# A change to a kernel

A Trainium2 kernel in raw Bass. Each change is traced through the code before it is run; then its result is given, and at the end why.

## The inputs

From the reference program:

~~~python
D_MODEL = 2048
BATCH = 1
SEQ = 256
DEPTH = 2
CHUNK = 64
N_META = 16
N_MIXERS = 2
N_S5_LAYERS = (DEPTH + 1) // 2
N_ATT_LAYERS = DEPTH // 2
EPS = 1e-6
S5_WIDTH = D_MODEL // 2
S5_GROUP = 16
S5_GROUPS = S5_WIDTH // S5_GROUP
S5_STATE = 64
DT_MIN = 1e-3
DT_MAX = 1e-1
HEAD_DIM = 64
N_HEADS = D_MODEL // HEAD_DIM
N_KV = N_HEADS // 8
GQA = N_HEADS // N_KV
Q_WIDTH = N_HEADS * HEAD_DIM
KV_WIDTH = N_KV * HEAD_DIM
WINDOW = 128
WINDOW_CHUNKS = WINDOW // CHUNK
REL_BUCKETS = 32
REL_MAX_DIST = 128
D_FF = 4 * D_MODEL
kernel_name = "hybrid_s5_swa_sink_streaming_trunk"
~~~

The reference program's inputs, by name, type and shape:

~~~text
x: float32 [1, 256, 2048]
meta_tokens: float32 [16, 2048]
norm_mix_gain: float32 [2, 2048]
norm_mlp_gain: float32 [2, 2048]
s5_w_in: float32 [1, 2048, 1024]
s5_log_dt: float32 [1, 64]
s5_a_re: float32 [1, 64, 64]
s5_a_im: float32 [1, 64, 64]
s5_b_re: float32 [1, 64, 64, 16]
s5_b_im: float32 [1, 64, 64, 16]
s5_c_re: float32 [1, 64, 16, 64]
s5_c_im: float32 [1, 64, 16, 64]
s5_d: float32 [1, 1024]
s5_w_glu: float32 [1, 1024, 1024]
s5_b_glu: float32 [1, 1024]
s5_w_out: float32 [1, 1024, 2048]
attn_w_qkv: float32 [1, 2048, 2560]
attn_q_gain: float32 [1, 64]
attn_k_gain: float32 [1, 64]
attn_sinks: float32 [1, 32]
attn_w_o: float32 [1, 2048, 2048]
rel_bias_table: float32 [32, 32]
mlp_w1: float32 [2, 2048, 8192]
mlp_w2: float32 [2, 8192, 2048]
~~~

## The kernel

This version passes the check below. Parts that the changes do not touch are left out, as marked.

~~~python
import math
from contextlib import ExitStack
import numpy as np
import concourse.bass as bass
from concourse import mybir
F32, F32R, I32 = mybir.dt.float32, mybir.dt.float32r, mybir.dt.int32
ACT, ALU, AX = mybir.ActivationFunctionType, mybir.AluOpType, mybir.AxisListType
D, NMETA, SEQ = 2048, 16, 256
L = NMETA + SEQ
KT = D // 128
EPS = 1e-6
WIDTH, GROUPS, GCH, STATE = D // 2, 64, 16, 64
CT = WIDTH // 128
PAIRS = GROUPS // 2
# ... lines 15 to 41 left out
V_GAIN, V_D, V_BGLU, V_QG, V_KG, NVEC = 0, 64, 72, 80, 81, 82
# ... lines 43 to 64 left out
def trunk(nc, x, meta, g_mix, g_mlp, w_in, log_dt, a_re, a_im, b_re, b_im, c_re, c_im, d_skip,
# ... lines 66 to 69 left out
    def sem(name):
        if name not in sems:
            sems[name] = ctx.enter_context(nc.semaphore(name))
        return sems[name]
    def sb(name, shape, dt=F32):
        return ctx.enter_context(nc.sbuf_tensor(name, shape, dt))
    def at(offset, name, shape, dt=F32):
        with ExitStack() as st:
            if offset:
                st.enter_context(nc.sbuf_tensor(f"below_{name}", [128, offset // 4], F32))
            return st.enter_context(nc.sbuf_tensor(name, shape, dt))
# ... lines 81 to 88 left out
    def view(ap, dims):
        return bass.AP(ap.tensor, ap.offset, [list(ap.ap[0])] + [list(d) for d in dims])
    with ctx:
        h = sb("h", [128, KT, L])
        raw = sb("raw", [128, RING, 2, 512])
        cst = sb("cst", [128, 6, 128])
        vecs = sb("vecs", [128, NVEC])
        hbglu = sb("hbglu", [128, 8])
        sinkb = sb("sinkb", [128, NH])
        var = sb("var", [128, L])
# ... lines 99 to 104 stand in the diff
        steps, mask8, mask16 = cst[:, 5, 0:25], cst[:, 5, 32:40], cst[:, 5, 40:56]
        HG, A0, AR, WS = 0, 34816, 52224, 139264
        whi = at(WS, "whi", [128, RING, 2, 512], F32R)
        wlo = at(WS + 16384, "wlo", [128, RING, 2, 512], F32R)
        hg_hi = at(HG, "hg_hi", [128, KT, L], F32R)
        hg_lo = at(HG + 17408, "hg_lo", [128, KT, L], F32R)
        a_hi = at(A0, "a_hi", [128, CT, L], F32R)
        a_lo = at(A0 + 8704, "a_lo", [128, CT, L], F32R)
        rbuf = at(AR, "rbuf", [128, 4, L])
        asq = at(AR + 4352, "asq", [128, 4, L])
        sqb = at(AR + 8704, "sqb", [128, 4, L])
        ssq = at(AR + 13056, "ssq", [128, 4, L])
        hg = at(HG, "hg", [128, KT, L])
        wb = at(HG + 17408, "wb", [128, CT, 2, 2, 128])
        gt = at(HG + 17408, "gt", [128, CT, 2, L], F32R)
# ... lines 120 to 126 stand in the diff
        braw = at(AR + 16384, "braw", [PAIRS, 2, 2 * STATE * GCH])
        bp = at(AR + 16384, "bp", [128, 2, 2, PAIRS * 32])
# ... lines 129 to 133 left out
        btmp = at(AR + 32768, "btmp", [128, 2, PAIRS, GCH])
        z = [at(A0 + 13056, "z0", [128, 2, 4 * CHUNKS]), at(AR + 37120, "z1", [128, 2, 4 * CHUNKS])]
        dssq = at(AR + 37120, "dssq", [128, 3, 128])
        biast = at(AR + 38656, "biast", [NH, NREL])
        oh = at(AR + 40000, "oh", [32, NREL])
        tbl = at(AR + 41344, "tbl", [32, NH])
        decay = [at(AR + 41472 + 2176 * k, f"decay{k}", [128, 4 * CHUNKS]) for k in range(2)]
# ... lines 141 to 159 stand in the diff
        bias_m = at(AR + 34816, "bias_m", [128, 2, NH, NMETA])
        qn = at(AR + 38912, "qn", [128, 4, SEQ])
        kk = at(AR + 43008, "kk", [128, NKV, 2, KEYS - 128 + CHUNK + SEQ])
        pnw = at(AR + 53760, "pnw", [128, HEADS, 128])
        pnm = at(AR + 57856, "pnm", [128, HEADS, NMETA])
# ... lines 165 to 169 left out
        vpad = at(AR + 67648, "vpad", [128, 2, NMETA + CHUNK + SEQ])
# ... lines 171 to 190 left out
        def load_half(sp, h0, i, src):
            if h0 >= RING:
                sp.wait_ge(sem("lo_split"), half(h0 - RING + 1, i))
            else:
                sp.wait_ge(sem("in_used"), N_IN - RING + h0 + 1)
            sp.dma_start(raw[:, h0 % RING, :, :], src).then_inc(s_raw[h0 % RING], 16)
        def split_hi(act, h0, i=None):
            k = h0 % RING
            n = 16 * ((N_IN + h0) // RING + 1)
            act.wait_ge(s_raw[k], n if i is None else n + 16 * (32 // RING) * i)
            if h0 >= RING:
                act.wait_ge(sem("half_used"), half(h0 - RING + 1, i))
            nc.scalar.activation(whi[:, k, :, :], raw[:, k, :, :], ACT.Copy).then_inc(sem("hi_split"), 1)
        def split_lo(dve, h0, i=None):
            k = h0 % RING
            dve.wait_ge(sem("hi_split"), half(h0 + 1, i))
            nc.vector.tensor_tensor(wlo[:, k, :, :], raw[:, k, :, :], whi[:, k, :, :],
                                    ALU.subtract).then_inc(sem("lo_split"), 1)
        def mm_half(pe, h0, i, bset, xh, xl, kt, cols, first, last, packed=False):
# ... lines 210 to 220 left out
        ALLT, REAL = slice(0, L), slice(NMETA, L)
        def mm_group(pe, h0, i, g0, gi, xh, xl, halves, cols, ready=None):
# ... lines 223 to 228 left out
        def norm_act(act, k, g, cols, written):
            act.wait_ge(*written)
            for t in range(4 * g, 4 * g + 4):
                last = nc.scalar.activation(gained[k][0][:, t, cols], h[:, t, cols], ACT.Copy,
                                            scale=vecs[:, V_GAIN + 16 * k + t:V_GAIN + 16 * k + t + 1])
# ... lines 234 to 236 left out
            nc.scalar.activation(sqb[:, :, cols], h[:, 4 * g:4 * g + 4, cols],
                                 ACT.Square).then_inc(sem("sq_ready"), 1)
# ... lines 239 to 249 left out
        def norm_pe(pe, k, bank, cols):
# ... lines 251 to 254 left out
            m.then_inc(sem("stat_ready"), 1)
        chain = [0]
        def link(ins):
            chain[0] += 1
            ins.then_inc(sem("dve_chain"), 1)
            nc.vector.wait_ge(sem("dve_chain"), chain[0])
        def newton(y, v, t):
            link(nc.vector.scalar_tensor_tensor(out=t, in0=v, scalar=-0.5, in1=y, op0=ALU.mult, op1=ALU.mult))
            link(nc.vector.tensor_tensor(t, t, y, ALU.mult))
            link(nc.vector.scalar_tensor_tensor(out=y, in0=t, scalar=1.5, in1=y, op0=ALU.add, op1=ALU.mult))
        def norm_var_dve(dve, k, cols):
            n = cols.stop - cols.start
            dve.wait_ge(sem("stat_ready"), k + 1)
# ... lines 268 to 283 stand in the diff
            h0, g0 = H + 32 * c, G + 6 * c
            atok = slice(0, cols.stop - cols.start)
            k = 1 + 2 * layer
            for g in range(2):
                def ready(j):
                    if c == 0 and g == 0 and j % 2 == 0:
                        pe.wait_ge(sem("hg_ready"), 4 * (k - 1) + j // 2 + 1)
                    if c == 0 and g == 0 and j == 6:
# ... lines 292 to 298 stand in the diff
                    if g == 0 and j % 2 == 0:
                        pe.wait_ge(sem("a_ready"), 16 * layer + 2 * c + j // 2 + 1)
                mm_group(pe, h0 + 16 + 4 * g, None, g0 + 2 + g, None, a_hi, a_lo, 4, atok, ready)
        def mm_wide(pe, h0, bset, kt, first, last):
            pe.wait_ge(sem("lo_split"), h0 + 1)
            k = h0 % RING
            for n in range(4):
                for t in range(2):
                    cols = slice(128 * n, 128 * n + 128)
# ... lines 308 to 312 left out
        def mlp1_pe(pe, c):
            h0, g0 = H_MLP1 + 32 * c, G_MLP1 + 6 * c
            for g in range(2):
                def ready(j):
                    if c == 0 and g == 0 and j % 2 == 0:
                        pe.wait_ge(sem("hg_ready"), 8 + j // 2 + 1)
                    if c == 0 and g == 0 and j == 6:
# ... lines 320 to 326 stand in the diff
                    mm_wide(pe, h0 + 8 * g + j, (g0 + g) % 2, 2 * j, j == 0, j == 7)
            for kk_, (g, j) in enumerate(W2_ORDER):
# ... lines 329 to 331 left out
                if j == 0 and c == 0:
                    for tb in range(2):
                        for t in range(4):
                            nc.tensor.matmul(acc[:, bank + tb, 128 * t:128 * t + 128],
                                             h[:, 4 * g + t, NMETA + 128 * tb:NMETA + 128 * tb + 128], ident,
# ... lines 337 to 397 left out
        def bias_load(eng, k):
# ... lines 399 to 403 left out
            else:
                pr, par = (k - 2) // 2, k % 2
                first = REL0 - NMETA - CHUNK * (2 * pr + par + 1) + 1
                eng.dma_start(bias_m[64 * par:64 * par + 64, pr, :, :],
                              bass.AP(bd.tensor, first, [[1, 64], [NREL, NH], [1, NMETA]])).then_inc(sem("bias_landed"), 16)
        def mlp_act(act, H, G, layer, c, i, cols, last_chunk):
            h0, g0 = (H + 32 * c, G + 6 * c) if i is None else (H, G)
            n = cols.stop - cols.start
            for j in range(32):
# ... lines 413 to 417 left out
                if layer == 0 and c == 0 and i is None and j in BIAS_AFTER:
                    if j == BIAS_AFTER[0]:
                        act.wait_ge(sem("bias_stored"), 16)
                        act.wait_ge(sem("g_ready"), CT)
                    bias_load(act, BIAS_AFTER.index(j))
                if ends in (0, 1):
                    cnt = 16 * layer + ends + (2 * c if i is None else 2 * i)
                    if layer:
# ... lines 426 to 428 left out
                        nc.scalar.activation(rbuf[:, :, 0:n], acc[:, low:low + 4, n:2 * n],
                                             ACT.Copy).then_inc(sem("low_part"), 1)
# ... lines 431 to 433 left out
                    nc.scalar.activation(asq[:, :, 0:n], rbuf[:, :, 0:n], ACT.Square).then_inc(sem("a_sq_ready"), 1)
                    act.wait_ge(sem("a_sq_ready"), cnt + 1)
                    nc.scalar.activation(a_hi[:, 4 * ends:4 * ends + 4, 0:n], asq[:, :, 0:n],
                                         ACT.Copy).then_inc(sem("a_hi_ready"), 1)
                if last_chunk and ends is not None and ends >= 2 and layer == 0:
                    norm_act(act, 2, ends - 2, ALLT, (sem("group_out"), g0 + ends + 1))
# ... lines 440 to 448 left out
        def _(sp):
            sp.dma_start(prow[:, 0, :], a_re[0].rearrange("(q g) p -> q (g p)", g=2)).then_inc(sem("par_landed"), 16)
            sp.dma_start(prow[:, 1, :], a_im[0].rearrange("(q g) p -> q (g p)", g=2)).then_inc(sem("par_landed"), 16)
            sp.dma_start(dtrow[:, :], log_dt[0].rearrange("(q g) -> q g", g=2)).then_inc(sem("par_landed"), 16)
            def x_block(b):
                for tb in range(2):
                    sp.dma_start(xs[:, tb, 512 * b:512 * b + 512],
                                 x[0, 128 * tb:128 * tb + 128, 512 * b:512 * b + 512]).then_inc(sem(f"x_landed{b}"), 16)
            def in_weights(k):
                g, j = k // 4, k % 4
                if k >= RING:
# ... lines 460 to 477 stand in the diff
                for g in range(n_groups):
                    for j in range(halves):
                        src = w[256 * j:256 * j + 256, col0 + 512 * g:col0 + 512 * g + 512]
                        load_half(sp, h0 + halves * g + j, None, src.rearrange("(t p) n -> p t n", p=128))
            def stream_mlp(H, layer):
                with sp.Fori(0, 8) as c:
                    for g in range(2):
                        for j in range(8):
                            src = w1[layer, 256 * j:256 * j + 256, bass.ds(c * 1024 + 512 * g, 512)]
                            load_half(sp, H + 8 * g + j, c, src.rearrange("(t p) n -> p t n", p=128))
# ... lines 488 to 493 left out
            stream(H_QKV, w_qkv[0], 1, 8, D)
            stream(H_QKV + 8, w_qkv[0], 4, 8)
            for k, (g, j) in enumerate(WO_ORDER):
                src = w_o[0, 256 * j:256 * j + 256, 512 * g:512 * g + 512]
                load_half(sp, H_WO + k, None, src.rearrange("(t p) n -> p t n", p=128))
            stream_mlp(H_MLP1, 1)
            for g in range(4):
                sp.wait_ge(sem("group_out"), G_MLP1 + 44 + g + 1)
                sp.dma_start(out[0].rearrange("(b p) n -> p b n", p=128)[:, :, 512 * g:512 * g + 512],
                             out_rows[:, :, 512 * g:512 * g + 512]).then_inc(sem("out_landed"), 16)
            sp.wait_ge(sem("out_landed"), 4 * 16)
# ... lines 505 to 510 stand in the diff
                m = tr(acc[:, 6, PAIRS * k:PAIRS * (k + 1)], prow[:, k, :], ident[0:PAIRS, 0:PAIRS])
            m.then_inc(sem("par_tr"), 1)
            pe.wait_ge(sem("gain_landed"), 16)
            tr(acc[:, 7, 0:KT], vrow[0:KT, :], ident[0:KT, 0:KT]).then_inc(sem("gain_tr"), 1)
            def x_unit(n):
                if n == 0:
                    pe.wait_ge(sem("ms_landed"), 16)
                if n % 2 == 0:
                    pe.wait_ge(sem(f"x_landed{n // 2}"), 32)
                if n >= 2:
                    pe.wait_ge(sem("x_out"), n - 1)
                for t in range(2):
                    k, bank = 2 * n + t, 2 + 2 * (n % 2) + t
                    tr(acc[:, bank, 0:NMETA], ms[:, 128 * k:128 * k + 128], ident[0:NMETA, 0:NMETA])
                    for tb in range(2):
                        m = tr(acc[:, bank, NMETA + 128 * tb:NMETA + 128 * tb + 128],
                               xs[:, tb, 128 * k:128 * k + 128], ident)
                m.then_inc(sem("x_tr"), 1)
            def b_turn(part):
                pe.wait_ge(sem("b_landed"), 32)
                pe.wait_ge(*((sem("par_out"), 1), (sem("gain_out"), 1))[part])
# ... lines 532 to 535 left out
            def c_turn(part):
                pe.wait_ge(sem(f"c_landed{part}"), 16 * 8)
# ... lines 538 to 542 left out
            def in_half(g, j):
                k = 4 * g + j
                if g == 0:
                    pe.wait_ge(sem("hg0_ready"), 2 * j + 2)
                if g == 1 and j == 0:
                    pe.wait_ge(sem("bc_ready"), 1)
                if g == 2 and j == 0:
                    pe.wait_ge(sem("kd_ready"), 1)
                if g == 3 and j == 0:
                    pe.wait_ge(sem("u_out"), 3)
                pe.wait_ge(s_raw[k % RING], 16 * (k // RING + 1))
                for n in range(2):
                    for t in range(4):
# ... lines 556 to 566 stand in the diff
            x_unit(6)
            x_unit(7)
# ... lines 569 to 594 stand in the diff
                pe.wait_ge(sem("bp_ready"), k // 2 + 1)
                for i in range(CT):
                    m = tr(acc[:, 2 + 2 * (k % 2) + i // 4, 128 * (i % 4):128 * (i % 4) + 128],
                           bp[:, k // 2, k % 2, 128 * i:128 * i + 128], ident)
# ... lines 599 to 601 left out
            in_half(1, 1)
            wb_turn(2)
            wb_turn(3)
            in_half(1, 2)
# ... lines 606 to 634 left out
            def s5_out(i):
# ... lines 636 to 647 left out
                pe.wait_ge(*((sem("zc_ready"), i + 1) if i < CT - 1 else (sem("zc_last"), 1)))
# ... lines 649 to 656 left out
            def glu_part(j, n0):
                pe.wait_ge(sem("g_ready"), 2 * j + 2)
                pe.wait_ge(sem("lo_split"), H_GLU + j + 1)
                if j == 0:
                    pe.wait_ge(*((sem("v_read"), CT) if n0 else (sem("u_out"), 4)))
                k = (H_GLU + j) % RING
                for n in range(n0, n0 + 2):
                    for t in range(2):
                        for p, (w, xx) in enumerate(((whi, g_hi), (whi, g_lo), (wlo, g_hi))):
                            m = nc.tensor.matmul(acc[:, n, 0:L], w[:, k, t, 128 * n:128 * n + 128], xx[:, 2 * j + t, :],
                                                 start=j == 0 and t == 0 and p == 0, stop=j == 3 and t == 1 and p == 2)
                if n0:
                    m.then_inc(sem("half_used"), 1)
            s5_in(0)
            responses()
# ... lines 672 to 678 stand in the diff
                for g, j in beside[i]:
                    in_half(g, j)
                if i >= 5:
                    glu_part(i - 5, 0)
# ... lines 683 to 693 stand in the diff
                def ready(j):
                    if g == 0 and j % 2 == 0:
                        pe.wait_ge(sem("z_ready"), j // 2 + 1)
                mm_group(pe, H_OUT + 4 * g, None, G_OUT + g, None, a_hi, a_lo, 4, ALLT, ready)
            for c in range(8):
                mlp_pe(pe, H_MLP0, G_MLP0, 0, c, ALLT)
# ... lines 700 to 739 left out
            def turn_probs(s):
# ... lines 741 to 748 left out
                tr(acc[:, 6, 128:256], pnm[:, :, :].rearrange("p a b -> p (a b)"),
                   ident).then_inc(sem("t_ready"), 1)
# ... lines 751 to 767 left out
            def attend(n, j):
# ... lines 769 to 778 left out
                    turn_probs(2 * n + 1)
                if j == 7 and n == NKV - 1:
# ... lines 781 to 787 stand in the diff
                    pe.wait_ge(sem("group_out"), G_QKV + g)
                if g == 2:
                    pe.wait_ge(sem("kv_read"), 1)
                def ready(j):
                    if g == 0 and j % 2 == 0:
                        pe.wait_ge(sem("hg_ready"), 4 + j // 2 + 1)
                    if g == 0 and j == 6:
                        pe.wait_ge(sem("group_out"), G_QKV)
                        norm_pe(pe, 2, STAT_BANK[2], ALLT)
# ... lines 797 to 807 left out
            for k, (g, j) in enumerate(WO_ORDER):
# ... lines 809 to 817 left out
                mm_half(pe, H_WO + k, None, WO_BANK[g], o_hi, o_lo, 2 * j, slice(0, SEQ), j == 0, j == 7, True)
# ... lines 819 to 821 left out
                mlp1_pe(pe, c)
        @block.scalar
# ... lines 824 to 832 stand in the diff
                b = 2 + 2 * (n % 2)
                for t in range(2):
                    op = nc.scalar.activation(hg[:, 2 * n + t, :], acc[:, b + t, 0:L], ACT.Copy,
                                              scale=vecs[:, 2 * n + t:2 * n + t + 1])
                op.then_inc(sem("hg0_ready"), 1)
                nc.scalar.activation(h[:, 2 * n:2 * n + 2, :], acc[:, b:b + 2, 0:L], ACT.Copy).then_inc(sem("x_out"), 1)
            def turns(src, dst_half, dst_full, ready, done):
                act.wait_ge(sem(ready), 1)
                nc.scalar.activation(dst_full, src, ACT.Sin, scale=SIN_FULL)
                nc.scalar.activation(dst_half, src, ACT.Sin, scale=SIN_FULL / 2).then_inc(sem(done), 1)
            def spread(dst, src, ready, n, done):
                act.wait_ge(sem(ready), n)
                for g in range(2):
                    ps = slice(64 * g, 64 * g + 64)
                    op = nc.scalar.activation(dst[ps, :, :].rearrange("p k (q g c) -> p k q g c", g=2, c=GCH)[:, :, :, g, :],
                                              src[ps, :, :, :], ACT.Copy)
                op.then_inc(sem(done), 1)
# ... lines 850 to 878 stand in the diff
                    act.wait_ge(sem("scan_ready"), i - 1)
                for a in range(4):
                    op = nc.scalar.activation(decay[i % 2][:, CHUNKS * a + 1:CHUNKS * (a + 1)], view(ones[:, 0:1], [[0, CHUNKS - 1]]), ACT.Copy,
                                              scale=prm[:, MAGT, 4 * i + a:4 * i + a + 1])
                op.then_inc(sem("decay_ready"), 1)
            def chunk_angles(k):
# ... lines 885 to 887 left out
                nc.scalar.activation(sinb[:, q, :], cosb[:, q, :], ACT.Sin, scale=SIN_FULL, bias=phase[:, 0:1])
                nc.scalar.activation(cosb[:, q, :], cosb[:, q, :], ACT.Abs, bias=phase[:, 1:2]).then_inc(sem("angle_abs"), 1)
                act.wait_ge(sem("angle_abs"), k + 1)
                nc.scalar.activation(cosb[:, q, :], cosb[:, q, :], ACT.Sin, scale=SIN_FULL,
                                     bias=phase[:, 2:3]).then_inc(sem("cos_ready"), 1)
            def wb_out(k):
                act.wait_ge(sem("wb_tr"), k + 1)
                b = 2 + 2 * (k % 2)
                nc.scalar.activation(wb[:, :, k // 2, k % 2, :],
                                     acc[:, b:b + 2, :].rearrange("p b (t n) -> p (b t) n", t=4),
# ... lines 898 to 903 stand in the diff
                                                  acc[:, 0:2, :].rearrange("p k (i q c) -> p k i q c", i=CT, c=GCH)[:, :, :, q, :],
                                                  ACT.Copy, scale=mask8[:, 2 * q + g:2 * q + g + 1])
# ... lines 906 to 916 left out
            for power in range(2):
# ... lines 918 to 925 stand in the diff
                nc.scalar.activation(thb[:, :, :], tb[:, :, :], ACT.Tanh, scale=math.sqrt(2 / math.pi)).then_inc(sem("th_ready"), 1)
# ... lines 927 to 933 stand in the diff
            for j in range(8):
                split_hi(act, H_GLU + j + RING)
                if j % 4 == 3:
# ... lines 937 to 940 left out
                    for n in range(4):
                        last = nc.scalar.activation(rbuf[:, n, :], acc[:, 4 * ((G_GLU + g) % 2) + n, 0:L], ACT.Tanh,
                                                    scale=0.5, bias=hbglu[:, 4 * g + n:4 * g + n + 1])
                    last.then_inc(sem("glu_tanh"), 1)
                    act.wait_ge(sem("group_out"), G_GLU + g + 1)
                    nc.scalar.activation(a_hi[:, 4 * g:4 * g + 4, :], rbuf[:, :, :], ACT.Copy,
                                         scale=0.5).then_inc(sem("z_hi_ready"), 1)
            for j in range(16):
                split_hi(act, H_OUT + j + RING)
                if j % 4 == 3:
                    norm_act(act, 1, j // 4, ALLT, (sem("group_out"), G_OUT + j // 4 + 1))
# ... lines 952 to 955 left out
            def inverse_root(v, y, ready, n, done):
# ... lines 957 to 959 left out
                nc.scalar.activation(y, y, ACT.Exp, scale=-0.5).then_inc(sem(done), 1)
            def q_squares(n):
                act.wait_ge(sem("group_out"), G_QKV + 2 + n)
                nc.scalar.activation(qsq[:, :, :], qn[:, :, :], ACT.Square).then_inc(sem("qsq_ready"), 1)
            def exps(s):
# ... lines 965 to 970 left out
                for hh in range(HEADS):
                    nc.scalar.activation(e[:, hh, :], p[:, hh, :], ACT.Exp, bias=small[:, b + 1, hh:hh + 1],
                                         accum_out=small[:, b + 3, hh:hh + 1])
                nc.scalar.activation(small[:, b + 4, :], small[:, b + 2, :], ACT.Exp).then_inc(sem("exp_ready"), 1)
            def turned(s):
# ... lines 976 to 978 left out
                nc.scalar.activation(ptm[:, :].rearrange("p (c q) -> p c q", q=CHUNK)[:, :, ::-1],
                                     acc[:, 6, 128:256].rearrange("p (c q) -> p c q", q=CHUNK),
                                     ACT.Copy).then_inc(sem("pt_ready"), 1)
            def out_rows(s):
                n, pr = s // 2, s % 2
                act.wait_ge(sem("o_made"), s + 1)
                nc.scalar.activation(o_sb[:, 4 * n:4 * n + 4, 128 * pr:128 * pr + 128],
                                     acc[:, 7, :].rearrange("p (t q) -> p t q", t=4), ACT.Copy).then_inc(sem("o_out"), 1)
            def out_hi(n):
# ... lines 988 to 990 left out
                nc.scalar.activation(o_hi[:, 4 * n:4 * n + 4, :], o_sb[:, 4 * n:4 * n + 4, :],
                                     ACT.Copy).then_inc(sem("o_hi_ready"), 1)
# ... lines 993 to 1003 left out
            for j in range(40):
# ... lines 1005 to 1012 left out
                if j == 7:
                    act.wait_ge(sem("group_out"), G_QKV + 1)
                    nc.scalar.activation(ksq[:, :, :], kvb[:, 0:2, :], ACT.Square).then_inc(sem("ksq_ready"), 1)
# ... lines 1016 to 1038 left out
        def _(pool):
# ... lines 1040 to 1043 left out
                pool.wait_ge(sem("pool_chain"), pchain[0])
            tt = nc.gpsimd.tensor_tensor
# ... lines 1046 to 1051 stand in the diff
                        src = c[0].rearrange("(t q g) c p -> t g q c p", t=4, g=2)[t, g]
                        pool.dma_start(craw[:, part, t, 64 * g:64 * g + 64], src).then_inc(sem(f"c_landed{part}"), 16)
# ... lines 1054 to 1060 left out
            pool.dma_start(sinkb[:, :], bass.AP(sinks.tensor, sinks.offset, [[0, 128], [1, NH]])).then_inc(sem("sink_landed"), 16)
# ... lines 1062 to 1070 left out
            pool.wait_ge(sem("cst_landed"), 16)
# ... lines 1072 to 1076 left out
            for i in range(CT - 1):
# ... lines 1078 to 1082 left out
                tt(zc[i % 2][:, :, :], z[i % 2][:, :, :], twice(cosb, i),
                   ALU.mult).then_inc(sem("zc_ready"), 1)
            pool.wait_ge(sem("g_ready"), CT)
# ... lines 1086 to 1092 left out
            for s in range(8):
# ... lines 1094 to 1099 left out
                tt(pnm[:, :, :], e_sb[s % 2][:, :, 128:KEYS], view(rd, [[1, HEADS], [0, NMETA]]),
                   ALU.mult).then_inc(sem("p_ready"), 1)
        @block.vector
# ... lines 1103 to 1108 stand in the diff
            dve.wait_ge(sem("par_landed"), 48)
            v.tensor_copy(prow[:, 2, :].rearrange("q (g p) -> q g p", g=2),
                          view(dtrow[:, :], [[1, 2], [0, STATE]])).then_inc(sem("dt_spread"), 1)
            dve.wait_ge(sem("par_tr"), 1)
            v.tensor_copy(prm[:, 0:3, :], acc[:, 6, 0:3 * PAIRS]).then_inc(sem("par_out"), 1)
            dve.wait_ge(sem("par_out"), 1)
            def exp_exact(dst, src):
                x_, k_, r_, q_ = P(T0), P(T1), P(T2), P(T3)
                link(ts(x_, src, -87.0, 88.0, ALU.max, ALU.min))
                link(ts(k_, x_, 1.4426950408889634, MAGIC, ALU.mult, ALU.add))
                link(ts(k_, k_, MAGIC, None, ALU.subtract))
# ... lines 1120 to 1144 left out
            def params_2():
                x_, k_, r_, q_, ki = P(T0), P(T1), P(T2), P(T3), P(T4).bitcast(I32)
                two, whole = P(AR2), P(AI2)
# ... lines 1148 to 1154 stand in the diff
                e = step(ts(k_, x_, 1.4426950408889634, MAGIC, ALU.mult, ALU.add))
                after(a)
                a = step(ts(whole, two, MAGIC, MAGIC, ALU.add, ALU.subtract))
                after(e)
                e = step(ts(k_, k_, MAGIC, None, ALU.subtract))
# ... lines 1160 to 1189 left out
                a = step(stt(out=angs[:, :, :], in0=angs[:, :, :], scalar=0.0, in1=angs[:, :, :],
# ... lines 1191 to 1193 left out
                step(ts(ki, k_, 127.0, None, ALU.add))
                after(e)
                e = step(stt(out=q_, in0=q_, scalar=1.0, in1=r_, op0=ALU.add, op1=ALU.mult))
# ... lines 1197 to 1202 stand in the diff
                tt(P(T1), P(T1), P(T2), ALU.add)
                dve.wait_ge(sem("turn_sines"), 1)
                link(tt(P(T0), P(SH), P(SH), ALU.mult))
                link(stt(out=P(T0), in0=P(T0), scalar=-2.0, in1=one, op0=ALU.mult, op1=ALU.add))
                tt(P(BRE), P(MAG), P(T0), ALU.mult)
                link(tt(P(BIM), P(MAG), P(SN), ALU.mult))
                v.reciprocal(P(T1), P(T1))
                link(tt(P(T2), P(BRE), one, ALU.subtract))
                tt(P(T3), P(T2), P(ARE), ALU.mult)
                link(tt(P(T4), P(BIM), P(AIM), ALU.mult))
# ... lines 1213 to 1227 left out
            def scale(dst, src, swapped, re, im, sign, done):
                f_re = view(P(re), [[0, 2], [1, PAIRS], [0, GCH]])
                f_im = view(P(im - 1), [[PAIRS, 2], [1, PAIRS], [0, GCH]]) if sign < 0 \
                    else view(P(im), [[-PAIRS, 2], [1, PAIRS], [0, GCH]])
                tt(dst[:, :, :, :], src, f_re, ALU.mult)
                link(tt(btmp[:, :, :, :], swapped, f_im, ALU.mult))
                tt(dst[:, :, :, :], dst[:, :, :, :], btmp[:, :, :, :], ALU.add).then_inc(sem(done), 1)
            def angle_sums(k):
                q = ANGLE_PART[k]
                n = q.stop - q.start
                tt(cosb[:, q, :].rearrange("p q (a b) -> p q a b", b=8),
                   view(angs[:, q, :], [[25, n], [1, 17], [0, 8]]),
                   view(angs[:, q, 17:18], [[25, n], [0, 17], [1, 8]]), ALU.add).then_inc(sem("angle_sum"), 1)
            def angle_wrap(k):
                dve.wait_ge(sem("angle_sum"), k + 1)
                flat = cosb[:, ANGLE_PART[k], :].rearrange("p q j -> p (q j)")
                stt(out=flat, in0=flat, scalar=1.0, in1=flat, op0=ALU.is_ge, op1=ALU.subtract).then_inc(sem("angle_ready"), 1)
            def u_out(g):
                dve.wait_ge(sem("in_used"), 4 * g + 4)
# ... lines 1247 to 1252 stand in the diff
            params_2()
            dve.wait_ge(sem("b_tr"), 2)
            scale(bc[0], acc[:, 6:8, :].rearrange("p k (c q) -> p k q c", c=GCH),
                  view(acc[:, 7, :], [[-512, 2], [1, PAIRS], [PAIRS, GCH]]), FRE, FIM, -1, "bc_ready")
# ... lines 1257 to 1277 stand in the diff
                     in1=vecs[:, V_KG:V_KG + 1], op0=ALU.mult, op1=ALU.mult))
            dve.wait_ge(sem("cos_ready"), 1)
            def rotate_in(i):
# ... lines 1281 to 1288 left out
                if i >= 2:
                    dve.wait_ge(sem("zc_ready"), i - 1)
# ... lines 1291 to 1302 left out
            def rotate_out(i):
# ... lines 1304 to 1313 left out
                if i == CT - 1:
                    tt(zc[i % 2][:, :, :], zz[:, :, :], twice(cosb, i),
                       ALU.mult).then_inc(sem("zc_last"), 1)
# ... lines 1317 to 1327 left out
            for s in range(CT + 2):
                if s == 2:
                    dve.wait_ge(sem("cos_ready"), 2)
                if s < CT:
# ... lines 1332 to 1334 left out
                if s >= 2:
                    s5_gelu(s - 2)
# ... lines 1337 to 1342 stand in the diff
                if s < CT:
# ... lines 1344 to 1353 stand in the diff
                    g = j // 4
                    if g:
                        dve.wait_ge(sem("z_ready"), 1)
                    dve.wait_ge(sem("g_ready"), CT)
# ... lines 1358 to 1389 left out
            def softmax_max(s):
# ... lines 1391 to 1399 left out
                tt(p[:, :, 128:KEYS], acc[:, 6, 0:128].rearrange("p (h k) -> p h k", k=NMETA),
                   view(root, [[1, HEADS], [0, NMETA]]), ALU.mult).then_inc(sem("s_read"), 1)
# ... lines 1402 to 1437 left out
            for j in range(40):
# ... lines 1439 to 1441 left out
                if j % 8 == 7:
# ... lines 1443 to 1453 left out
                    else:
                        if g > 1:
                            dve.wait_ge(sem("s_ready"), 2 * g - 2)
                        tt(qn[:, :, :].rearrange("p t (c q) -> p (t c) q", q=CHUNK)[:, :, ::-1],
                           acc[:, 0:2, :].rearrange("p b (c q) -> p (b c) q", q=CHUNK),
                           view(rstd[:, REAL], [[0, 4], [1, SEQ]]), ALU.mult).then_inc(sem("group_out"), 1)
# ... lines 1460 to 1462 left out
                if j == 9:
                    dve.wait_ge(sem("kv_stat"), 1)
                    ts(kv_[:, :, :], acc[:, 4:6, 0:L], EPS, None, ALU.add).then_inc(sem("kv_mean"), 1)
# ... lines 1466 to 1505 left out
def kernel(**inputs):
# ... lines 1507 to 1509 left out
    consts, onehot = shape_constants()
# ... lines 1511 to 1519 left out
~~~

## The check

Each version is built for the chip and then run in the instruction-level simulator with its race detector on. The run must end, and the outputs must be finite and agree with the reference within bounds. A version can fail by a data race, a semaphore race, a deadlock, NaN or inf, wrong values, a read of memory that it has not written, or a refusal by the build. The simulator fills memory that was never written with NaN and refuses most reads of bytes that still belong to an earlier tile. The race detector takes semaphore waits and drains, with what follows from them, as order. Queue order serves between TensorE's matmuls and transposes, except in the row-tile case below; on another engine it does not order a compute instruction's write after an earlier compute instruction's read, whatever the distance. It also counts as data races, when nothing orders them, two engines on one PSUM bank and 32-partition quadrant, reads included; two matmuls from different row tiles of one tiling mode into one bank and quadrant; and two Pool instructions in which different Q7 cores both read or both write the same 16 partitions, the cores being counted from each operand's start partition. A wait on an engine's compute instruction covers its earlier compute instructions. Most reads of SBUF or PSUM bytes last written under another tensor's name are refused, padding included.

## Change 1, to the kernel above

~~~diff
--- before.py
+++ after.py
@@ -99,6 +99,8 @@
         rs0 = sb("rs0", [128, L])
         rstd = sb("rstd", [128, L])
         phase = sb("phase", [128, 4])
+        ssqc = sb("ssqc", [128, 6])
+        roots = sb("roots", [128, 4, 3])
         acc = ctx.enter_context(nc.psum_tensor("acc", [128, 8, 512], F32))
         ident, ones, block64 = cst[:, 0, :], cst[:, 1, :], cst[:, 2, :]
         mask2, mask32 = cst[:, 3, :], cst[:, 4, :]
@@ -120,7 +122,8 @@
         g_hi, g_lo = gt[:, :, 0, :], gt[:, :, 1, :]
         u = at(A0, "u", [128, CT, L])
         rot = at(A0 + 8704, "rot", [128, 2, 4 * CHUNKS])
-        angs = at(A0 + 8704, "angs", [128, PAIRS, 25])
+        angs = at(AR + 69760, "angs", [128, PAIRS, 25])
+        ms2 = at(A0 + 11904, "ms2", [128, D // 8])
         angr = at(AR + 61568, "angr", [128, PAIRS, 25])
         ca = at(AR, "ca", [128, 2, 2, CT, 128])
         craw = at(AR, "craw", [128, 2, 4, 128])
@@ -141,19 +144,18 @@
         prow = at(AR + 41472, "prow", [PAIRS, 3, 128])
         dtrow = at(AR + 43008, "dtrow", [PAIRS, 2])
         kd = at(AR + 45824, "kd", [128, 2, CT, 128])
+        warm = at(AR + 45824, "warm", [128, 128])
         prm = at(AR + 54016, "prm", [128, 27, PAIRS])
         cc = at(AR + 57472, "cc", [128, 2, PAIRS, GCH])
         cw = [at(AR + 61568 + 4096 * k, f"cw{k}", [128, 2, PAIRS, GCH]) for k in range(2)]
         bc = [at(AR + 73856 + 4096 * k, f"bc{k}", [128, 2, PAIRS, GCH]) for k in range(2)]
         dg = at(AR + 82048, "dg", [128, CT, 64])
         eye = at(AR + 84096, "eye", [128, 64])
-        ssqc = at(AR + 84352, "ssqc", [128, 4])
         vrow = at(AR + 84368, "vrow", [NVEC, 128])
         cosb = at(WS - 2048, "cosb", [128, PAIRS, CHUNKS])
         sinb = at(WS - 2048 + 17408, "sinb", [128, PAIRS, CHUNKS])
-        xs = at(WS - 2048, "xs", [128, 2, D])
-        ms = at(WS - 2048 + 16384, "ms", [NMETA, D])
-        ms2 = at(WS - 2048 + 24576, "ms2", [128, D // 8])
+        xs = at(HG + 17408, "xs", [128, 2, D])
+        ms = at(A0, "ms", [NMETA, D])
         s_sb = [at(AR + 4608 * k, f"s_sb{k}", [128, HEADS, KEYS]) for k in range(2)]
         e_sb = [at(AR + 9216 + 4608 * k, f"e_sb{k}", [128, HEADS, KEYS]) for k in range(2)]
         bias_w = at(AR + 18432, "bias_w", [128, NH, 128])
@@ -268,16 +270,16 @@
             nc.vector.tensor_scalar(var[:, cols], acc[:, STAT_BANK[k], 0:n], 1.0 / D, EPS, ALU.mult,
                                     ALU.add).then_inc(sem("var_ready"), 1)
         def norm_root_dve(dve, k, cols):
-            dve.wait_ge(sem("rs0_ready"), k + 1)
+            dve.wait_ge(sem("rs0_ready"), k)
             link(nc.vector.tensor_copy(rstd[:, cols], rs0[:, cols]))
             newton(rstd[:, cols], var[:, cols], rs0[:, cols])
         def norm_rstd_dve(dve, k, cols):
             norm_var_dve(dve, k, cols)
             norm_root_dve(dve, k, cols)
         def norm_rstd_act(act, k, cols):
-            act.wait_ge(sem("var_ready"), k + 1)
+            act.wait_ge(sem("var_ready"), k)
             nc.scalar.activation(rs0[:, cols], var[:, cols], ACT.Ln).then_inc(sem("ln_ready"), 1)
-            act.wait_ge(sem("ln_ready"), k + 1)
+            act.wait_ge(sem("ln_ready"), k)
             nc.scalar.activation(rs0[:, cols], rs0[:, cols], ACT.Exp, scale=-0.5).then_inc(sem("rs0_ready"), 1)
         STAT_BANK = [4, 4 * ((G_MLP0 + 1) % 2), 4 * ((G_QKV + 1) % 2), 4 * ((G_MLP1 + 1) % 2)]
         def mlp_pe(pe, H, G, layer, c, cols):
@@ -292,7 +294,7 @@
                         pe.wait_ge(sem("group_out"), g0)
                         norm_pe(pe, k, STAT_BANK[k], cols)
                 if c == 0 and g == 1:
-                    pe.wait_ge(sem("var_ready"), k + 1)
+                    pe.wait_ge(sem("var_ready"), k)
                 mm_group(pe, h0 + 8 * g, None, g0 + g, None, *gained[k], 8, cols, ready)
             for g in range(4):
                 def ready(j):
@@ -320,7 +322,7 @@
                         pe.wait_ge(sem("group_out"), g0)
                         norm_pe(pe, 3, STAT_BANK[3], REAL)
                 if c == 0 and g == 1:
-                    pe.wait_ge(sem("var_ready"), 4)
+                    pe.wait_ge(sem("var_ready"), 3)
                 pe.wait_ge(sem("group_out"), g0 + (2 * g - 2 if c else g - 1))
                 for j in range(8):
                     ready(j)
@@ -460,18 +462,18 @@
                     sp.wait_ge(sem("in_used"), k - RING + 1)
                 src = w_in[0][512 * j:512 * j + 512, 256 * g:256 * g + 256]
                 sp.dma_start(raw_in(k % RING), src.rearrange("(t p) n -> p t n", p=128)).then_inc(s_raw[k % RING], 16)
+            sp.dma_start(ms[:, :], meta).then_inc(sem("ms_landed"), 16)
             x_block(0)
-            sp.dma_start(ms[:, :], meta).then_inc(sem("ms_landed"), 16)
             x_block(1)
             for part, b in enumerate((b_re, b_im)):
                 sp.dma_start(braw[:, part, :], b[0].rearrange("(q g) p c -> q (g p c)", g=2)).then_inc(sem("b_landed"), 16)
             in_weights(0)
+            sp.dma_start(ms2[:, :], bass.AP(meta.tensor, meta.offset,
+                                            [[D // 8, 8], [D, NMETA], [1, D // 8]])).then_inc(sem("ms2_landed"), 16)
             x_block(2)
             in_weights(1)
             x_block(3)
             in_weights(2)
-            sp.dma_start(ms2[:, :], bass.AP(meta.tensor, meta.offset,
-                                            [[D // 8, 8], [D, NMETA], [1, D // 8]])).then_inc(sem("ms2_landed"), 16)
             for k in range(3, N_IN):
                 in_weights(k)
             def stream(h0, w, n_groups, halves, col0=0):
@@ -505,6 +507,11 @@
         @block.tensor
         def _(pe):
             tr = nc.tensor.transpose
+            def warm_up(n):
+                for _ in range(n):
+                    nc.tensor.matmul(acc[:, 0, 0:128], warm[:, :], warm[:, :], start=True, stop=True)
+            pe.wait_ge(sem("warm_ready"), 1)
+            warm_up(4)
             pe.wait_ge(sem("ident_landed"), 16)
             pe.wait_ge(sem("dt_spread"), 1)
             for k in range(3):
@@ -556,11 +563,12 @@
                         m = nc.tensor.matmul(acc[:, IN_BANK[g] + n, 0:L], raw_in(k % RING)[:, t, 128 * n:128 * n + 128],
                                              hg[:, 4 * j + t, :], start=j == 0 and t == 0, stop=j == 3 and t == 3)
                 m.then_inc(sem("in_used"), 1)
+            warm_up(6)
             for n in range(4):
                 x_unit(n)
+            in_half(0, 0)
             b_turn(0)
             b_turn(1)
-            in_half(0, 0)
             x_unit(4)
             x_unit(5)
             in_half(0, 1)
@@ -569,26 +577,31 @@
             in_half(0, 2)
             c_turn(0)
             c_turn(1)
+            pe.wait_ge(sem("ssqc_ready"), 1)
+            pe.wait_ge(sem("steps_landed"), 16)
+            nc.tensor.matmul(acc[0:NMETA, 2, 0:2], mask16, ssqc[:, 4:6], start=True,
+                             stop=True).then_inc(sem("meta_ssq"), 1)
             in_half(0, 3)
             pe.wait_ge(sem("vec_landed"), 16 * 9)
             tr(acc[:, 3, 0:NVEC], vrow[:, :], ident[0:NVEC, 0:NVEC]).then_inc(sem("start_tr"), 1)
             pe.wait_ge(sem("bias_in_landed"), 32)
+            pe.wait_ge(sem("sums_made"), 1)
             nc.tensor.matmul(acc[0:NH, 2, 0:NREL], tbl[:, :], oh[:, :], start=True,
                              stop=True).then_inc(sem("start_tr"), 1)
+            in_half(1, 0)
             pe.wait_ge(sem("cst_landed"), 16)
             pe.wait_ge(sem("dssq_ready"), 1)
             pe.wait_ge(sem("cc_out"), 1)
             for tb in range(2):
                 nc.tensor.matmul(acc[:, 4, NMETA + 128 * tb:NMETA + 128 * tb + 128], ones, dssq[:, tb, :],
                                  start=True, stop=True, skip_group_check=True)
-            nc.tensor.matmul(acc[:, 4, 0:NMETA], ones, dssq[:, 2, 0:NMETA], start=True, stop=True,
+            nc.tensor.matmul(acc[:, 4, 0:NMETA], ones[0:NMETA, :], dssq[0:NMETA, 2, 0:NMETA], start=True, stop=True,
                              skip_group_check=True).then_inc(sem("stat_ready"), 1)
-            in_half(1, 0)
             def wb_turn(k):
                 if k == 0:
                     pe.wait_ge(sem("start_out"), 2)
                 if k == 1:
-                    pe.wait_ge(sem("var_ready"), 1)
+                    pe.wait_ge(sem("rstd_out"), 1)
                     pe.wait_ge(sem("cc_out"), 2)
                 if k >= 2:
                     pe.wait_ge(sem("wb_ready"), k - 1)
@@ -672,7 +685,7 @@
             s5_in(1)
             in_half(1, 3)
             in_half(2, 0)
-            beside = {1: [(2, 1), (2, 2)], 2: [(2, 3)], 3: [(3, 0), (3, 1)], 4: [(3, 2), (3, 3)], 5: [], 6: []}
+            beside = {1: [(2, 1)], 2: [(2, 2), (2, 3)], 3: [(3, 0), (3, 1)], 4: [(3, 2), (3, 3)], 5: [], 6: []}
             for i in range(1, CT - 1):
                 s5_in(i + 1)
                 s5_out(i - 1)
@@ -683,11 +696,10 @@
             s5_out(CT - 2)
             for j in range(2):
                 glu_part(j, 2)
-            glu_part(2, 0)
-            glu_part(2, 2)
             s5_out(CT - 1)
-            for n in range(2):
-                glu_part(3, 2 * n)
+            for j in (2, 3):
+                glu_part(j, 0)
+                glu_part(j, 2)
             pe.wait_ge(sem("g_ready"), CT)
             mm_group(pe, H_GLU + 4, None, G_GLU + 1, None, g_hi, g_lo, 4, ALLT)
             for g in range(4):
@@ -781,7 +793,7 @@
                     values(2 * n + 1)
             for g in range(5):
                 if g == 1:
-                    pe.wait_ge(sem("var_ready"), 3)
+                    pe.wait_ge(sem("var_ready"), 2)
                 if g >= 3:
                     values(2 * (g - 3) + 1)
                 if g >= 1:
@@ -824,9 +836,10 @@
         def _(act):
             act.dma_start(cst[:, 0, :], consts[:, 0:128]).then_inc(sem("ident_landed"), 16)
             act.dma_start(vrow[0:KT, :], g_mix[0].rearrange("(a b) -> a b", b=128)).then_inc(sem("gain_landed"), 16)
-            act.dma_start(cst[:, 1:6, :], consts[:, 128:768].rearrange("p (a b) -> p a b", a=5)).then_inc(sem("cst_landed"), 16)
+            act.dma_start(cst[:, 5, 0:56], consts[:, 640:696]).then_inc(sem("steps_landed"), 16)
             act.wait_ge(sem("gain_tr"), 1)
             nc.scalar.activation(vecs[:, 0:KT], acc[:, 7, 0:KT], ACT.Copy).then_inc(sem("gain_out"), 1)
+            act.dma_start(cst[:, 1:5, :], consts[:, 128:640].rearrange("p (a b) -> p a b", a=4)).then_inc(sem("cst_landed"), 16)
             act.wait_ge(sem("gain_out"), 1)
             def x_unit(n):
                 act.wait_ge(sem("x_tr"), n + 1)
@@ -850,29 +863,36 @@
             for n in range(3):
                 x_unit(n)
             turns(P(F1), P(SH), P(SN), "turn_ready", "turn_sines")
-            for n in range(3, 8):
+            def squares(part):
+                act.wait_ge(sem("sums_zero"), 1)
+                for b in range(2):
+                    cols = slice(1024 * part, 1024 * part + 1024)
+                    op = nc.scalar.activation(xs[:, b, cols], xs[:, b, cols], ACT.Square,
+                                              accum_out=ssqc[:, 2 * part + b:2 * part + b + 1])
+                return op
+            x_unit(3)
+            squares(0)
+            act.wait_ge(sem("ms2_landed"), 16)
+            nc.scalar.activation(ms2[:, :], ms2[:, :], ACT.Square, accum_out=ssqc[:, 4:5])
+            for n in range(4, 8):
                 x_unit(n)
-            for b in range(2):
-                nc.scalar.activation(xs[:, b, :], xs[:, b, :], ACT.Square, accum_out=ssqc[:, b:b + 1])
+            squares(1).then_inc(sem("ssqc_ready"), 1)
             for part in range(2):
                 act.wait_ge(sem("c_tr"), part + 1)
                 nc.scalar.activation(cc[:, part, :, :], acc[:, 4 + part, :].rearrange("p (q c) -> p q c", c=GCH),
                                      ACT.Copy, scale=(1.0, -1.0)[part]).then_inc(sem("cc_out"), 1)
-            act.wait_ge(sem("ms2_landed"), 16)
-            nc.scalar.activation(ms2[:, :], ms2[:, :], ACT.Square,
-                                 accum_out=ssqc[:, 2:3]).then_inc(sem("ssqc_ready"), 1)
-            act.wait_ge(sem("ssqc_ready"), 1)
-            act.wait_ge(sem("cst_landed"), 16)
-            for b in range(2):
-                nc.scalar.activation(dssq[:, b, :], ident, ACT.Copy, scale=ssqc[:, b:b + 1])
-            nc.scalar.activation(dssq[:, 2, 0:NMETA], mask16, ACT.Copy, scale=ssqc[:, 2:3]).then_inc(sem("dssq_ready"), 1)
             act.wait_ge(sem("bp_zero"), 1)
             spread(bp[:, 0, :, :], bc[0], "bc_ready", 1, "bp_ready")
-            norm_rstd_act(act, 0, ALLT)
             act.wait_ge(sem("bp_zero"), 2)
             spread(bp[:, 1, :, :], bc[1], "bc_ready", 2, "bp_ready")
+            act.wait_ge(sem("roots_ready"), 1)
+            for b in range(2):
+                nc.scalar.activation(dssq[:, b, :], ident, ACT.Copy, scale=roots[:, 1, b:b + 1])
+            nc.scalar.activation(dssq[0:NMETA, 2, 0:NMETA], ident[0:NMETA, 0:NMETA], ACT.Copy,
+                                 scale=roots[0:NMETA, 1, 2:3]).then_inc(sem("dssq_ready"), 1)
             def decays(i):
                 if i == 0:
+                    act.wait_ge(sem("cst_landed"), 16)
                     act.wait_ge(sem("decay_zero"), 1)
                     act.wait_ge(sem("square_ready"), 1)
                 if i >= 2:
@@ -898,6 +918,7 @@
                                      ACT.Copy).then_inc(sem("wb_ready"), 1)
             def responses_out():
                 act.wait_ge(sem("kd_tr"), 1)
+                act.wait_ge(sem("steps_landed"), 16)
                 for g in range(2):
                     for q in range(4):
                         op = nc.scalar.activation(kd[:, :, :, 32 * q + 16 * g:32 * q + 16 * g + 16],
@@ -918,8 +939,11 @@
                 spread(ca[:, power, :, :, :].rearrange("p k i n -> p k (i n)"), cw[power], "cw_ready", power + 1, "ca_ready")
             responses_out()
             chunk_angles(1)
-            SPLIT_AT = {2: 0, 4: 1, 6: 2, 7: 3}
+            SPLIT_AT = {2: 0, 4: 1, 6: 2}
             for i in range(CT):
+                if i == CT - 1:
+                    act.wait_ge(sem("zc_last"), 1)
+                    split_hi(act, 3)
                 act.wait_ge(sem("y_ready"), i + 1)
                 nc.scalar.activation(tb[:, :, :], y_of(i), ACT.Square, scale=math.sqrt(0.044715)).then_inc(sem("ysq_ready"), 1)
                 act.wait_ge(sem("t_made"), i + 1)
@@ -927,7 +951,7 @@
                 if i + 2 < CT:
                     decays(i + 2)
                 if i in SPLIT_AT:
-                    act.wait_ge(*((sem("zc_ready"), i + 1) if i < CT - 1 else (sem("zc_last"), 1)))
+                    act.wait_ge(sem("zc_ready"), i + 1)
                     split_hi(act, SPLIT_AT[i])
                 act.wait_ge(sem("gh_ready"), i + 1)
                 nc.scalar.activation(view(g_hi[:, i, :], BY_CHUNK), ghb[:, :, :], ACT.Copy, scale=0.5).then_inc(sem("g_hi_ready"), 1)
@@ -1046,6 +1070,7 @@
             rows = [(V_GAIN + 16 * k, (g_mix, g_mlp)[k % 2][k // 2].rearrange("(a b) -> a b", b=128)) for k in (1, 2, 3)]
             rows += [(V_D, d_skip[0].rearrange("(a b) -> a b", b=128)),
                      (V_BGLU, b_glu[0].rearrange("(a b) -> a b", b=128))]
+            pool.wait_ge(sem("x_landed0"), 32)
             for part, c in enumerate((c_re, c_im)):
                 for t in range(4):
                     for g in range(2):
@@ -1103,6 +1128,9 @@
         def _(dve):
             v = nc.vector
             tt, ts, stt = v.tensor_tensor, v.tensor_scalar, v.scalar_tensor_tensor
+            v.memset(warm[:, :], 0.0).then_inc(sem("warm_ready"), 1)
+            v.memset(roots[:, :, :], 1.0)
+            v.memset(ssqc[:, :], 0.0).then_inc(sem("sums_zero"), 1)
             for k, turn in enumerate((SIN_FULL / 2, 0.5, -SIN_FULL / 4)):
                 op = v.memset(phase[:, k:k + 1], turn)
             op.then_inc(sem("phase_ready"), 1)
@@ -1148,7 +1176,7 @@
                 wide = [[1, PAIRS], [0, 25]]
                 n_ = view(steps, [[0, PAIRS], [1, 25]])
                 dve.wait_ge(sem("turn_ready"), 1)
-                dve.wait_ge(sem("cst_landed"), 16)
+                dve.wait_ge(sem("steps_landed"), 16)
                 e = step(ts(x_, P(LRE), -87.0, 88.0, ALU.max, ALU.min))
                 a = step(ts(two, P(F1), 2.0, None, ALU.mult))
                 after(e)
@@ -1197,6 +1225,7 @@
                 after(e)
                 link(ts(ki, ki, 23, None, ALU.logical_shift_left))
                 link(stt(out=P(MAG), in0=q_, scalar=1.0, in1=P(T4), op0=ALU.add, op1=ALU.mult))
+                dve.wait_ge(sem("cst_landed"), 16)
                 one = ones[:, 0:PAIRS]
                 tt(P(T1), P(ARE), P(ARE), ALU.mult)
                 link(tt(P(T2), P(AIM), P(AIM), ALU.mult))
@@ -1247,6 +1276,19 @@
                 b = (0, 6, 0, 0)[g]
                 tt(u[:, 2 * g:2 * g + 2, :], acc[:, b:b + 2, 0:L], view(rstd[:, :], [[0, 2], [1, L]]),
                    ALU.mult).then_inc(sem("u_out"), 1)
+            def token_roots():
+                y, vr, t = roots[:, 1, :], roots[:, 2, :], roots[:, 3, :]
+                dve.wait_ge(sem("ssqc_ready"), 1)
+                tt(roots[:, 0, 0:2], ssqc[:, 0:2], ssqc[:, 2:4], ALU.add)
+                dve.wait_ge(sem("meta_ssq"), 1)
+                v.tensor_copy(roots[0:NMETA, 0, 2:3], acc[0:NMETA, 2, 0:1]).then_inc(sem("sums_made"), 1)
+                dve.wait_ge(sem("sums_made"), 1)
+                link(ts(vr, roots[:, 0, :], 1.0 / D, EPS, ALU.mult, ALU.add))
+                link(ts(t.bitcast(I32), vr.bitcast(I32), 1, None, ALU.logical_shift_right))
+                link(ts(y.bitcast(I32), t.bitcast(I32), -1.0, float(0x5F3759DF), ALU.mult, ALU.add))
+                for _ in range(3):
+                    newton(y, vr, t)
+                ts(y, y, 1.0, None, ALU.mult).then_inc(sem("roots_ready"), 1)
             def both(t):
                 return t[:, :, :, :], t[:, ::-1, :, :]
             params_1()
@@ -1257,21 +1299,21 @@
             dve.wait_ge(sem("bc_ready"), 1)
             scale(bc[1], *both(bc[0]), BRE, BIM, -1, "bc_ready")
             params_3()
+            angle_sums(0)
+            angle_wrap(0)
+            token_roots()
             dve.wait_ge(sem("start_tr"), 1)
             v.tensor_copy(vecs[:, KT:], acc[:, 3, KT:NVEC]).then_inc(sem("start_out"), 1)
+            dve.wait_ge(sem("cc_out"), 2)
+            scale(cw[0], *both(cc), BRE, BIM, 1, "cw_ready")
             dve.wait_ge(sem("start_tr"), 2)
             v.tensor_copy(biast[:, :], acc[0:NH, 2, 0:NREL]).then_inc(sem("start_out"), 1)
-            dve.wait_ge(sem("ssqc_ready"), 1)
-            angle_sums(0)
-            angle_wrap(0)
-            norm_var_dve(dve, 0, ALLT)
-            dve.wait_ge(sem("cc_out"), 2)
-            scale(cw[0], *both(cc), BRE, BIM, 1, "cw_ready")
-            norm_root_dve(dve, 0, ALLT)
+            dve.wait_ge(sem("stat_ready"), 1)
+            v.tensor_copy(rstd[:, :], acc[:, 4, 0:L]).then_inc(sem("rstd_out"), 1)
+            dve.wait_ge(sem("rstd_out"), 1)
             u_out(0)
             dve.wait_ge(sem("cw_ready"), 1)
             scale(cw[1], *both(cc), AR2, AI2, 1, "cw_ready")
-            angle_sums(1)
             dve.wait_ge(sem("start_out"), 2)
             ts(hbglu[:, :], vecs[:, V_BGLU:V_BGLU + 8], 0.5, None, ALU.mult)
             link(stt(out=vecs[:, V_KG:V_KG + 1], in0=vecs[:, V_QG:V_QG + 1], scalar=HD ** -0.5,
@@ -1337,6 +1379,7 @@
                 if s < CT:
                     scan(s)
                 if s == 0:
+                    angle_sums(1)
                     angle_wrap(1)
                 if s >= 2:
                     s5_low(s - 2)
@@ -1344,10 +1387,10 @@
                     rotate_out(s)
                 if s in (4, 6, 8):
                     split_lo(dve, s // 2 - 2)
+                if s == CT:
+                    split_lo(dve, 3)
                 if 1 <= s <= CT:
                     s5_cubic(s - 1)
-                if s == CT + 1:
-                    split_lo(dve, 3)
             for j in range(8):
                 split_lo(dve, H_GLU + j + RING)
                 if j % 4 == 3:
~~~

### Trace

1. Hunks in order.
- `ssqc` and `roots` become base tensors. `angs`, `ms2`, `xs`, `ms` move, and `warm` is new.
- `rs0_ready`, `var_ready`, `ln_ready` thresholds drop by one.
- SP issues `ms` and `ms2` earlier.
- PE gets `warm_up` (bank 0), an earlier `in_half(0, 0)` and `in_half(1, 0)`, a `meta_ssq` matmul (bank 2), a 16-row stat matmul (bank 4), new `beside`, new GLU order.
- ACT splits the `cst` load (`steps_landed`, `cst_landed`), squares in two parts, builds `dssq` from `roots`, moves `split_hi(3)`.
- Pool waits `x_landed0`.
- DVE adds memsets, `token_roots`, `rstd_out`, a later `angle_sums(1)`, an earlier `split_lo(3)`.

2. Space. The base is 17408+16384+3072+328+32+128+3*1088+16 = 40632. Adding 24+48 gives 40704. The highest printed tensor, `wlo`, ends at 139264+32768 = 172032. The sum is 212736. Rounding each tensor to 32 bytes adds 24+16+8+16 = 64, giving 212800. The Trainium skill's SBUF page leaves about 208 KiB, 212992 bytes. It fits, with under 200 bytes to spare.

3. `xs`, 17408 to 33792, lies over `wb`. `wb_out` waits `wb_tr`. PE signals that after every `x_unit` and after `pe.wait_ge(sem("ssqc_ready"), 1)`, so transposes and squares are both done. `hg` ends at 17408, so there is no overlap.

4. `ms`, 34816 to 43008, lies over `u`. `u_out(0)` waits `in_used` 4, after `x_unit(7)` in PE order. `ms2`, 46720 to 47744, lies inside `rot` (43520 to 47872). Its only reader is the ACT square, which `ssqc_ready` covers, and DVE waits that in `token_roots` before any `rotate_in`.

5. `angs` is now AR+69760 to 72960. `cw1` ends at 69760 and `bc0` starts at 73856. Does `angs` survive until `angle_sums(1)` at s=0? No printed tensor of the S5 phase touches it; `vpad` (67648 to 70336) belongs to attention. The tensors of lines 129 to 133 are left out. `angle_wrap(1)` still waits `angle_sum` 2, and its place at s=0 is unchanged.

6. `warm`, AR+45824, 512 bytes, sits on `kd`. DVE zeroes it before `warm_ready`, and PE reads after the wait. `kd` is written by ACT after `kd_tr`, later on PE. Bank 0 has no reader until `in_half(0, *)` rewrites it with `start`.

7. Split constants. `consts[:, 640:696]` fills `cst[:, 5, 0:56]`, covering steps, mask8 and mask16. DVE steps, ACT mask8 and PE mask16 each wait `steps_landed`. `ones` in `params_2` now has its own `cst_landed` wait, `decays(0)` also, and PE's stat matmuls too. ACT's read of `ident` follows `gain_tr`, which PE gave after `ident_landed`. Pool's uses after `cst_landed` are left out.

8. Squares. `squares(0)` overwrites columns 0 to 1023 after `x_tr` 4, units 0 to 3. `squares(1)` overwrites 1024 to 2047 after `x_tr` 8. Sums go to `ssqc` 0,1 and 2,3, and the meta sum to 4. Column 5 keeps the memset zero, and `sums_zero` orders the memset before the sums.

9. `meta_ssq` writes bank 2. Does ACT still read `x_unit(6)` there? `ssqc_ready` follows ACT's units 4 to 7, so that read is over. The output is 16 rows by 2 columns, and partition 16a+t reaches row t. The bias matmul into bank 2 waits `sums_made`, so DVE's read is finished.

10. `token_roots`. Rows 16 to 127 of column 2 hold 1.0 from the memset, so no NaN is read. The memset is ordered before the writes through `sums_zero`, ACT and `ssqc_ready`. The magic seed is computed in fp32, as the VectorE page says integers are, off by tens of counts near 1e9, which is harmless. Three Newton steps take a 3.4% error below fp32 rounding. Each step is linked. Shift and arithmetic are separate instructions.

11. Stat matmuls. `dssq[:, b, :]` is ident scaled by the root, and the ones product broadcasts it over partitions. The meta product contracts rows 0 to 15, exactly those written. `cc_out` 1 frees bank 4. `rstd` is copied and waited on before `u_out(0)`. `wb_turn(1)` writes banks 4 and 5 after `rstd_out` and `cc_out` 2.

12. `in_half(1, 0)` writes banks 6 and 7 early. It waits `bc_ready` 1, raised by the third op of the scale that reads both. Weight slot k=4 needs only `in_used` 1. `in_half(0, 0)` before `b_turn` needs `hg0_ready` 2, from ACT unit 0 and unit 1 only (two per wait index at j=0).

13. Startup cycle? DVE reaches `token_roots` after `bc_ready` 2. PE gives `meta_ssq` once ACT has squared. ACT then waits only `c_tr`, `bp_zero`, `bc_ready` and `roots_ready`. DVE next wants `start_tr` 1, `cc_out` 2, `start_tr` 2, then `stat_ready`. PE supplies `start_tr` 1, `start_tr` 2 and `stat_ready` in that order, needing `sums_made`, `bc_ready` and `dssq_ready`; ACT supplies `cc_out`. No loop closes.

14. Renumbering. The first norm no longer raises `var_ready`, so norms 1, 2, 3 are increments 1, 2, 3, and waits k, 2 and 3 agree. `stat_ready` is still raised by the first norm, and its k+1 stays.

15. `split_hi(3)` writes `whi[3]`, 151552 to 155648: `cosb` of i=6 and 7 and the first 1024 bytes of `sinb`. It now precedes `y_ready` 8. Can Pool still read `cosb` for i=6? At i=6 ACT waited `zc_ready` 7, Pool's last product. `zc_last` covers DVE's i=7 read.

16. `split_lo(3)` at s=8 writes `wlo[3]`, over `sinb` of i=6 and 7. It waits `hi_split` 4, which follows `zc_last`, so DVE reads up to it are ordered. Anything after it in `rotate_out` is left out. Deadlock? `s5_gelu(6)` and `s5_low(6)` come first in step 8; ACT finishes i=6 and goes to the split without needing cubic 7. PE's fourth GLU half comes after `s5_out(7)`, which needs only `zc_last` among the printed waits. `glu_part(2, *)` needs `lo_split` 3, given earlier at s=8.

17. `beside` still completes group 2 at i=2, so `in_used` 12 arrives before `s5_in(4)` as before.

18. Weighing. No printed line yields a fault. The riskiest new access is `split_hi(3)` over `cosb`, closed by `act.wait_ge(sem("zc_ready"), i + 1)` at i=6 and by `zc_last`. Residual risk lies in the hidden tensors near AR+69760, the hidden Pool reads, and the little spare space. The forecast is a pass.

Verdict before the run: it passes the check (chance of passing: 80 in 100).

### Result

The version passed the check. It also gave the right result on a Trainium2 chip.

## Why change 1 passed

A near version read memory that it had not written, or went out of bounds:

~~~text
RuntimeError: Attempt to read data for sbuf tensor angs (id: 47) accessed memory that's potentially conflicting with
  - rot (line 80, 
~~~

From that version to this one:

~~~diff
--- before.py
+++ after.py
@@ -123,5 +123,5 @@
         u = at(A0, "u", [128, CT, L])
         rot = at(A0 + 8704, "rot", [128, 2, 4 * CHUNKS])
-        angs = at(A0 + 8704, "angs", [128, PAIRS, 25])
+        angs = at(AR + 69760, "angs", [128, PAIRS, 25])
         ms2 = at(A0 + 11904, "ms2", [128, D // 8])
         angr = at(AR + 61568, "angr", [128, PAIRS, 25])
~~~

The easiest place to break is the life of `angs`. The change takes `angle_sums(1)` out of the startup and puts it in the `if s == 0:` branch, after `scan(s)`. From then on `angs` must survive the first S5 steps.

At its old place, `at(A0 + 8704, "angs", [128, PAIRS, 25])`, it fills bytes 43520 to 46720. `rot`, also at `A0 + 8704`, fills 43520 to 47872 and so covers all of it. The near version kept that address and was refused on a read of `angs`, with `rot` named as the conflicting tensor. The writer is likely `rotate_in(0)`, whose body is left out; the message prints no instruction.

The line that keeps it right is `angs = at(AR + 69760, "angs", [128, PAIRS, 25])`, bytes AR+69760 to AR+72960. `cw[1]` ends at AR+69760 and `bc[0]` starts at AR+73856, so both stay clear. In the kernel before the change the shared address was harmless, because `angle_sums(1)` ran before the loop.

The deciding rule comes from the check and the message: most reads of bytes last written under another tensor's name are refused in the simulator. Semaphores between the engines do not help, since the contents are already replaced. What a chip does with the near version was not run.

The trace in hindsight. The forecast was right. Step 5 decided it: it asks whether `angs` lasts until s=0 and bounds the new place by `cw1` and `bc0`. It does not compare the old place with `rot`, although step 4 has the range of `rot`, and step 18 calls `split_hi(3)` the riskiest access instead. The pass settles the doubts of step 18 for the simulator: no hidden tensor spoils `angs`, Pool's left-out reads are ordered, and the space fits. Steps 5, 7 and 16 rested partly on left-out lines, and step 2 on an assumed rounding to 32 bytes.

To carry over. When a change moves the last read of an overlaid buffer to a later phase, list every tensor sharing its bytes and check whether one is written before that read; a matching new address must be clear over the whole longer life.
